# A change to a kernel

A Trainium2 kernel in raw Bass. Each change is traced through the code before it is run; then its result is given, and at the end why.

## The inputs

From the reference program:

~~~python
D_MODEL = 2048
BATCH = 1
SEQ = 256
DEPTH = 2
DEC_BATCH = 8
DEC_SEQ = 1
PAST_LEN = 256
PAGE_SIZE = 128
N_EVEN = (DEPTH + 1) // 2
N_ODD = DEPTH // 2
BLOCK = 128
SB_HEADS = 8
SB_HEAD_DIM = D_MODEL // 16
SB_W = SB_HEADS * SB_HEAD_DIM
SB_BIAS_INIT = -6.0
RET_HEADS = 8
RET_DK = D_MODEL // 16
RET_DV = 2 * RET_DK
RET_QK_W = RET_HEADS * RET_DK
RET_V_W = RET_HEADS * RET_DV
RET_ROPE_BASE = 10000.0
AB_IN = 3 * SB_W + 2 * RET_QK_W + 2 * RET_V_W
AB_OUT = SB_W + RET_V_W
SSM_EXPAND = 2
SSM_D_INNER = SSM_EXPAND * D_MODEL
SSM_HEAD_DIM = 64
SSM_HEADS = SSM_D_INNER // SSM_HEAD_DIM
SSM_GROUPS = 8
SSM_HPG = SSM_HEADS // SSM_GROUPS
SSM_D_STATE = 128
SSM_CONV = 4
SSM_CONV_DIM = SSM_D_INNER + 2 * SSM_GROUPS * SSM_D_STATE
SSM_IN = SSM_D_INNER + SSM_CONV_DIM + SSM_HEADS
D_FF = 11 * D_MODEL // 4
FFN_CONV = 3
LN_EPS = 1e-5
NORM_EPS = 1e-5
DN_ALPHA = (2 * DEPTH) ** 0.25
DN_BETA = (8 * DEPTH) ** -0.25
~~~

The reference program's inputs, by name, type and shape:

~~~text
x_prompt: float32 [1, 256, 2048]
x_sample: float32 [8, 1, 2048]
cache_k: float32 [1, 20, 128, 8, 128]
cache_v: float32 [1, 20, 128, 8, 128]
page_table: int32 [8, 2]
state_ret: float32 [1, 8, 8, 128, 256]
state_ssm: float32 [1, 8, 64, 64, 128]
state_ssm_conv: float32 [1, 8, 3, 6144]
state_ffn_conv: float32 [2, 8, 2, 11264]
ln1_g: float32 [2, 2048]
ln1_b: float32 [2, 2048]
ln2_g: float32 [2, 2048]
ln2_b: float32 [2, 2048]
w_in_ab: float32 [1, 2048, 9216]
w_out_ab: float32 [1, 3072, 2048]
sb_bias: float32 [1, 8]
w_in_ssd: float32 [1, 2048, 10304]
conv_w_ssd: float32 [1, 4, 6144]
conv_b_ssd: float32 [1, 6144]
dt_bias: float32 [1, 64]
a_log: float32 [1, 64]
d_skip: float32 [1, 64]
norm_w_ssd: float32 [1, 4096]
w_out_ssd: float32 [1, 4096, 2048]
w_up: float32 [2, 2048, 11264]
conv_w_ffn: float32 [2, 3, 11264]
conv_b_ffn: float32 [2, 11264]
w_down: float32 [2, 5632, 2048]
~~~

## The kernel

This version passes the check below. Parts that the changes do not touch are left out, as marked.

~~~python
from contextlib import ExitStack
import math
import numpy as np
import concourse.bass as bass
from concourse import mybir
F32 = mybir.dt.float32
F32R = mybir.dt.float32r
I32 = mybir.dt.int32
ALU = mybir.AluOpType
ACT = mybir.ActivationFunctionType
AX = mybir.AxisListType
P = 128
D = 2048
SEQ = 256
NB = 8
T = SEQ + NB
KT = D // P
# ... lines 18 to 23 left out
FF = 11 * D // 4
FT = FF // P
SSM_IN = 2 * D
# ... lines 27 to 38 left out
CK = 4
CN = 4
CW = CK * CN * P
WARM = 12
NRAW = 6
NHI = 4
XB = KT // CK
# ... lines 46 to 58 left out
class Step:
    def __init__(self, base, reg=None):
        self.base, self.reg = base, reg
    def at(self, times, plus):
        fixed = self.base * times + plus
        return fixed if self.reg is None else self.reg * times + fixed
    def next(self):
        return Step(self.base + 1, self.reg)
class Phase:
    def __init__(self, name, iters, panels, kc, ring, turn=0, raw_turn=0):
        self.name, self.iters, self.panels, self.kc, self.ring = name, iters, panels, kc, ring
        self.body, self.turn, self.raw_turn = panels * kc, turn, raw_turn
    def raw(self, j):
        return raw_slot(j, self.body, self.raw_turn)
    def hi(self, j):
# ... lines 74 to 76 left out
def plan():
# ... lines 78 to 85 left out
    raw, hi = [], []
    for ph in phases:
# ... lines 88 to 91 left out
        for _ in range(ph.iters):
            raw += [ph.raw(j) for j in range(ph.body)]
            hi += [ph.hi(j) for j in range(ph.body)]
# ... lines 95 to 99 left out
    def previous(slots):
        last, out = {}, []
        for n, s in enumerate(slots):
            out.append(last.get(s, -1))
            last[s] = n
        return out
    return {ph.name: ph for ph in phases}, phases, c, uses, previous(raw), previous(hi)
# ... lines 107 to 127 left out
def att_uses():
# ... lines 129 to 139 left out
    order = sorted(at, key=at.get)
    assert len(set(at.values())) == len(order)
    return at, {use: n for n, use in enumerate(order)}
# ... lines 143 to 153 left out
def misc_uses():
    order = []
    for j in range(64):
        for n in range(4):
            g, r = slot_of(j, n)
            if (j, n) == (2, 0):
                order.append(("tok", 0))
            if r == YT_AT and 1 <= g:
                order.append(("yt", g - 1))
            if r == HS_AT and 0 <= g:
                order.append(("hs", g))
            if r == bt_at(g) and -1 <= g < G - 1:
                order.append(("bt", g + 1))
            if r == CB_AT and -1 <= g < G - 1:
                order.append(("cb", g + 1))
            if r == st_at(g) and -1 <= g < G - 1:
                order.append(("st", g + 1))
            if r in XT_AT and -1 <= g < G - 1:
                order.append(("xt", 2 * (g + 1) + XT_AT.index(r)))
            if r == LAST_YT and g == G - 1:
                order.append(("yt", g))
            kind, gz = ended(j, 2)
            if kind == "z" and n == 2:
                order.append(("zs", gz))
    order.append(("zs", G - 1))
    return {use: n for n, use in enumerate(order)}
# ... lines 180 to 218 left out
    put("sinq", sin)
    put("cosk", cos * np.float32(SCALE))
    put("sink", sin * np.float32(SCALE))
    gap = (query - key).astype(np.float64)
    put("decay", np.concatenate([np.where(gap >= 0, g ** np.maximum(gap, 0), 0.0) for g in GAMMA], 1))
    put("tend", np.stack([g ** (255.0 - (ch * 128 + j)) for g in GAMMA for ch in range(2)], 1))
    return c
PARAM = {}
def param_layout():
    at = 0
    for name, width in (("lng", 4 * KT), ("lnb", 4 * KT), ("sbias", H), ("sbrow", 2), ("fcw", DEPTH * 3 * 2 * FT),
                        ("fcb", DEPTH * 2 * FT), ("scw", 4 * CT), ("scb", CT), ("dskip", XST),
                        ("normw", XST), ("dtb", 1), ("alog", 1)):
        PARAM[name] = (at, at + width)
        at += width
    return at
PARAM_W = param_layout()
OUT_SHAPES = {
    "y": (P, KT, T), "kv": (P, 2 * H, T), "retp": (P, H, 256), "rets": (NB, P, H * 256),
    "ssmp": (P, XST, P), "ssms": (4 * G, P, 1024),
    "sconv": (P, CT, 11), "sconv_old": (P, CT, 2, NB), "fconv": (DEPTH, P, 2 * FT, 10),
    "fconv_old": (DEPTH, P, 2 * FT, NB),
}
# ... lines 242 to 248 stand in the diff
    "ring_in0", "ring_in1", "ring_in2", "ring_out0", "ring_out1", "ring_out2", "rot_c", "rot_done",
    "hb_full", "hb_free", "ret_out0", "ret_out1", "stk_zero", "stk_hi", "rs_km", "ob_full", "rs_new",
    "reads_zero", "qd_zero", "qd_set", "rs_y", "ysr_in", "rn_sq", "rn_half", "rn_inv", "rn_a",
    "sb_na", "sb_e", "sb_L", "sb_lf", "sb_m", "sb_arg", "sb_cap", "sb_w",
    "zq_zero", "zq_set", "page_used", "pg_a", "pg_d", "pg_turn", "wt_in", "wz_zero", "wz_set", "yrow_in",
    "yrow_turn", "ya_in", "gr_gated",
    "dt_raw", "dt_a", "dt_c", "cum_out", "cd_out", "cd_in", "sel_in", "decay_in0", "decay_in1",
    "state_in0", "state_in1", "state_in2", "state_out0", "state_out1", "state_out2", "state_aged", "state_new",
    "state_read", "xds_out", "dts_zero", "xbc_in0", "xbc_in1", "ys_zero", "ys_copied", "ys_skip", "cz_zero", "cz_set",
    "head_gap", "head_e", "head_w", "pair_heads", "pair_y", "ssmp_out", "misc_full", "misc_free",
    "z_gated", "z_sq", "z_half", "z_inv", "z_normed",
)
def build(nc, d):
    ctx = ExitStack()
    def sb(name, shape, dt=F32):
        return ctx.enter_context(nc.sbuf_tensor(name, shape, dt))
    def sem(name):
        return ctx.enter_context(nc.semaphore(name))
    with ctx:
        with nc.sbuf_tensor("lo", [P, NRAW, CW], F32R) as lo:
            pass
        raw = sb("raw", [P, NRAW, CW])
        x_ = sb("x", [P, KT * T])
        xh = sb("xh", [P, KT, T], F32R)
        xl = sb("xl", [P, KT, T], F32R)
        pj = sb("pj", [P, AB_TILES * T])
        with nc.sbuf_tensor("hi_plain", [P, NHI, CW], F32) as hi_plain:
            pass
        hi = sb("hi", [P, NHI, CW], F32R)
# ... lines 278 to 284 left out
        lsum = sb("lsum", [P, T])
# ... lines 286 to 298 left out
        def carve(tensor, at, *shape):
# ... lines 300 to 303 left out
            elif len(shape) == 3:
# ... lines 305 to 314 left out
        acc = [ctx.enter_context(nc.psum_tensor(f"acc{n}", [P, 512], F32)) for n in range(4)]
        aux = [ctx.enter_context(nc.psum_tensor(f"aux{n}", [P, 512], F32)) for n in range(4)]
        raw_end, hi_end = raw[:, NRAW - 1, :], hi_plain[:, NHI - 1, :]
        raw_endr, hi_endr = lo[:, NRAW - 1, :], hi[:, NHI - 1, :]
        outer, reads, att, heads = aux
        ring = [carve(x_, 1024 * n, 1024)[0] for n in range(3)]
        unit = [v.rearrange("p (h e) -> p h e", h=4) for v in ring]
        page = [v.rearrange("p (h e) -> p h e", h=H) for v in ring]
# ... lines 323 to 382 left out
        zinv = lsum
        banks_y, _, bank_ys, misc = aux
        LP = AB_TILES - 8
        lsq = pt[:, LP:LP + 8, :]
        lone = [pt[:, (FT if l == 1 else LP + CK):(FT if l == 1 else LP + CK) + CN, :] for l in range(4)]
        ldel2 = [pt[:, LP + (5 if l == 1 else 2), :] for l in range(4)]
        lvar = [pt[:, LP + (6 if l == 1 else 3), :] for l in range(4)]
        FIRST = (XB - 1) * CK
# ... lines 391 to 404 left out
        R = {n: sem(n) for n in SIGNALS}
# ... lines 406 to 408 left out
        def load_chunk(eng, ph, i, j):
# ... lines 410 to 412 left out
            if ph.name in ("out_ab", "out_ssd") and i.reg is None and ph.raw(j) == NRAW - 1:
# ... lines 414 to 421 left out
        def hi_wait(ph, i, j):
            if i.reg is None:
# ... lines 424 to 428 left out
            if back is None:
                return None
            if i.reg is not None:
                back = min(back, ph.chunk0 + i.base * ph.body + j)
            return i.at(ph.body, ph.chunk0 + j + 1 - back)
        def split_hi(act, ph, i, j, src):
# ... lines 435 to 437 left out
            if w is not None:
                act.wait_ge(used, w)
            if ph.ring:
                kc, s = j % ph.kc, j % 4
                act.activation(xh[:, CK * s:CK * s + CK, :], src[:, CK * kc:CK * kc + CK, :], ACT.Copy)
            act.activation(hi[:, ph.hi(j), :], raw[:, r, :], ACT.Copy).then_inc(hi_done, 1)
        def split_lo(dve, ph, i, j, src):
            dve.wait_ge(hi_done, i.at(ph.body, ph.chunk0 + j + 1))
            if ph.ring:
                kc, s = j % ph.kc, j % 4
                dve.tensor_tensor(xl[:, CK * s:CK * s + CK, :], src[:, CK * kc:CK * kc + CK, :],
                                  xh[:, CK * s:CK * s + CK, :].bitcast(F32), ALU.subtract)
            r = ph.raw(j)
            dve.tensor_tensor(lo[:, r, :], raw[:, r, :], hi[:, ph.hi(j), :].bitcast(F32),
                              ALU.subtract).then_inc(lo_done, 1)
        def split_loop(eng, ph, split, src, evac, first=0, end=None, led=0, follow=None, mid=None, front=None,
                       early=None, skip=0, late=None, taps_first=False):
            end = ph.iters if end is None else end
            if first == 0:
                for j in range(led, min(LOOK, ph.body * ph.iters)):
                    split(eng, ph, Step(0), j, src)
            def body(i, last, front=None):
                since = Step(i.base - first, i.reg)
                for j in range(ph.body):
                    n = j + LOOK
                    ends = j % ph.kc == ph.kc - 1 and not (last and j == ph.body - 1)
                    if early is not None and ends:
                        early(eng, ph, i, j // ph.kc, since.at(ph.panels, j // ph.kc))
                    first_body = i.reg is None and i.base == 0
                    if first_body and j < skip:
                        pass
                    elif taps_first and first_body and j == ph.kc - 1:
                        pass
                    elif n < ph.body:
                        split(eng, ph, i, n, src)
                    elif not last:
                        split(eng, ph, i.next(), n - ph.body, src)
                    elif follow is not None:
                        follow(n - ph.body)
                    if last and mid is not None:
                        mid(j)
                    if front is not None:
                        front(j)
                    if late is not None and first_body:
                        late(j)
                    if taps_first and first_body and j == ph.kc - 1:
                        evac(eng, ph, i, 0, since.at(ph.panels, 0), lambda: split(eng, ph, i, n, src))
                    elif j % ph.kc == ph.kc - 1:
                        evac(eng, ph, i, j // ph.kc, since.at(ph.panels, j // ph.kc))
            stop = end - 1 if end == ph.iters else end
            if front is not None:
                body(Step(0), False, front)
                if stop > 1:
                    with eng.Fori(0, stop - 1) as r:
                        body(Step(1, r), False)
            elif skip:
                body(Step(0), False)
                if stop > 1:
                    with eng.Fori(0, stop - 1) as r:
                        body(Step(1, r), False)
            elif stop - first > 1:
                with eng.Fori(0, stop - first) as r:
                    body(Step(first, r), False)
            elif stop > first:
                body(Step(first), False)
            if end == ph.iters:
                body(Step(end - 1), True)
        def wait_acc(eng, ph, i, pb, n):
            if n < 3:
                eng.wait_ge(acc_done, i.at(3 * ph.panels, ph.acc0 + 3 * pb + n + 1))
            else:
                eng.wait_ge(used, i.at(ph.body, ph.chunk0 + pb * ph.kc + ph.kc))
        def products(pe, ph, split=None, side=None, front=None, inner=None):
            def body(i, last=False, front=None):
                for j in range(ph.body):
                    pb, kc = j // ph.kc, j % ph.kc
                    pe.wait_ge(lo_done, i.at(ph.body, ph.chunk0 + j + 1))
# ... lines 515 to 548 stand in the diff
            elif whole:
                with pe.Fori(0, whole) as r:
                    body(Step(0, r))
            if side is not None:
                body(Step(whole), True)
        @block.sync
        def _(sp):
            for ph in ORDER:
                for j in range(ph.body):
                    if ph.name == "ab" and j < XB:
                        part = slice(CK * T * j, CK * T * (j + 1))
                        sp.dma_start(x_[:, part], d["x"][:, part]).then_inc(R[f"x_in{j}"], 16)
                    load_chunk(sp, ph, Step(0), j)
                if ph.iters > 1:
                    with sp.Fori(0, ph.iters - 1) as r:
                        for j in range(ph.body):
                            load_chunk(sp, ph, Step(1, r), j)
        @block.gpsimd
        def _(pool):
            pool.memset(vstk[0:96, :].bitcast(F32), 0.0).then_inc(R["stk_zero"], 1)
            pool.memset(kstk[0:96, :].bitcast(F32), 0.0).then_inc(R["stk_zero"], 1)
            for q in range(XB):
                pool.wait_ge(R[f"x_in{q}"], 16)
            pool.dma_start(cons[:, :], d["const"][:, 0:2 * P]).then_inc(R["consts_in"], 16)
# ... lines 573 to 584 left out
            pool.wait_ge(R["x_lo"], XB)
# ... lines 586 to 740 left out
            for q in range(XB):
                pool.wait_ge(R["ln_a"], 3 * KT + CK * (q + 1))
                part = slice(CK * T * q, CK * T * (q + 1))
                pool.dma_start(d["y"][:, part], x_[:, part]).then_inc(R["y_out"], 16)
            pool.wait_ge(R["y_out"], 16 * XB)
# ... lines 746 to 748 left out
        def _(act):
# ... lines 750 to 752 left out
            def conv_base(w, bias, dst, silu, spill=False):
                def evac(eng, ph, i, pb, q):
                    for n in range(CN):
# ... lines 756 to 759 left out
                        a(dst(q, n), acc[n][:, 0:T], ACT.Identity, bias=col(bias), scale=col(w))\
                            .then_inc(R["conv_base"], 1)
                        if spill:
                            eng.wait_ge(R["conv_done"], ch + 1)
                            a(stage[:, n, :], acc[n][:, 0:T], ACT.Copy).then_inc(drained, 1)
# ... lines 765 to 774 left out
            def x_high(q):
                act.wait_ge(R[f"x_in{q}"], 16)
                a(xh[:, CK * q:CK * q + CK, :], x[:, CK * q:CK * q + CK, :], ACT.Copy).then_inc(R["x_hi"], CK)
            def att_ready(*use):
                act.wait_ge(R["att_full"], ATT[use] + 1)
            def copy_tile(p, n, name, i):
# ... lines 781 to 783 left out
                a(pt[:, AB_TILE[name] + 4 * i + n, :], acc[n][:, 0:T], ACT.Copy).then_inc(drained, 1)
            def gate_tile(p, n, i):
# ... lines 786 to 790 left out
                a(stage[:, n, :], acc[n][:, 0:T], ACT.Silu).then_inc(drained, 1)
            def ret_keys(h):
# ... lines 793 to 796 left out
                for c in range(2):
                    ins = a(ktw[:, c, :], att[:, c * P:c * P + P], ACT.Identity, scale=tend[:, h, c:c + 1])
# ... lines 799 to 832 left out
            def ret_squares(h):
# ... lines 834 to 837 left out
                a(stage[:, 2 * (h % 2):2 * (h % 2) + 2, :], pt[:, VR + 2 * h:VR + 2 * h + 2, :], ACT.Square)\
                    .then_inc(R["rn_sq"], 1)
            def ret_inverse(h):
# ... lines 841 to 843 left out
                a(zinv[:, :], att[:, 0:T], ACT.Ln, bias=eps_col, scale=1.0 / 256).then_inc(R["att_free"], 1)
                act.wait_ge(R["att_free"], ATT["rn", h] + 1)
                a(zinv[:, :], zinv[:, :], ACT.Exp, scale=-0.5).then_inc(R["rn_inv"], 1)
            def sb_z(h):
# ... lines 848 to 850 left out
                a(sbz[h % 2], att[:, 0:384], ACT.Identity, bias=par_of("sbias")[:, h:h + 1], scale=SCALE)\
# ... lines 852 to 872 left out
            for j in range(ab.body):
                for n in range(CN):
# ... lines 875 to 881 left out
                    if n == 0:
                        if j + LOOK < XB:
# ... lines 884 to 886 left out
                        else:
                            k = j + LOOK - ab.body
                            act.wait_ge(R["hb_free"], H + CK * (k + 1))
# ... lines 890 to 922 left out
                    if s == KPAGE_AT[-1] + 1:
# ... lines 924 to 926 left out
                        for c in range(2):
                            o = slice(256 * c, 256 * c + 256)
                            ins = a(pgz[:, o], reads[:, o], ACT.Identity, bias=par_of("sbrow")[:, c:c + 1], scale=SCALE)
# ... lines 930 to 945 left out
            def squares_ln(l, ph):
                def mid(j):
                    k = j - (ph.body - ph.kc)
                    if 1 <= k <= 3:
# ... lines 950 to 953 left out
                        if k == 3:
                            act.wait_ge(R["ln_cen"], 9 * l + 6)
                        if l == 2:
                            act.wait_ge(R["sconv_out"], 32)
                        half = CK if k > 1 else 0
                        a(lsq[:, half:half + CK, :], x[:, CK * (k - 1):CK * k, :], ACT.Square).then_inc(R["ln_sq"], 1)
                return mid
            def biased(l, q):
                act.wait_ge(R["x_lo"], XB * (l + 1) + q + 1)
                for t in range(CK * q, CK * q + CK):
                    a(x[:, t, :], x[:, t, :], ACT.Identity, bias=lnb[:, l, t:t + 1]).then_inc(R["ln_a"], 1)
            def last_biased(l):
                def late(j):
                    if j == 4:
                        biased(l, 2)
                        biased(l, 3)
                return late
            def norm(l):
                if l < 3:
                    split_hi(act, lead[l][2][0], Step(0), 2, None)
                for n in range(CN):
                    if n == 1:
                        a(small[:, 2:3], small[:, 1:2], ACT.Sqrt)
                    act.wait_ge(drained, part_done(l, n))
# ... lines 978 to 983 stand in the diff
                    act.wait_ge(R["ln_norm"], KT * l + CK * q + CK)
                    for t in range(CK * q, CK * q + CK):
                        a(x[:, t, :], x[:, t, :], ACT.Identity, bias=lnb[:, l, t:t + 1], scale=lng[:, l, t:t + 1])\
                            .then_inc(R["ln_a"], 1)
                if l == 3:
                    for q in range(XB):
                        finished(q)
                    return
                split_hi(act, lead[l][3][0], Step(0), 3, None)
                for q in range(XB):
                    for t in range(CK * q, CK * q + CK):
                        act.wait_ge(R["ln_norm"], KT * l + t + 1)
                        a(xh[:, t, :], x[:, t, :], ACT.Identity, bias=lnb[:, l, t:t + 1]).then_inc(R["x_hi"], 1)
                    if q in (1, 2):
                        biased(l, q - 1)
            def no_evac(eng, ph, i, pb, q):
                pass
            def ffn(layer):
                up, down = PHASES[f"up{layer}"], PHASES[f"down{layer}"]
                def silu(q):
                    a(stage[:, 0:2, :], stage[:, 0:2, :], ACT.Silu).then_inc(R["conv_silu"], 1)
                base = conv_base(fcw[:, layer, 2, :], fcb[:, layer, :], lambda q, n: stage[:, n, :], silu)
                def evac(eng, ph, i, pb, q):
                    eng.wait_ge(R["ffn_tile"], q + (layer * (FT // 2) + 1))
                    base(eng, ph, i, pb, q)
                def summed(eng, ph, i, pb, q):
                    if i.reg is None and i.base == 0 and pb == 0:
# ... lines 1011 to 1030 left out
            split_loop(act, PHASES["out_ab"], split_hi, pt, no_evac, led=LOOK, follow=ahead_of(0),
                       mid=squares_ln(0, PHASES["out_ab"]), front=last_gate)
# ... lines 1033 to 1059 left out
            a(wendT[0:NH, :], cumT[0:NH, :], ACT.Exp, bias=cumT[0:NH, SEQ - 1:SEQ], scale=-1.0).then_inc(R["dt_a"], 1)
# ... lines 1061 to 1065 left out
            def conv_tile(j, n, x):
                wait_acc(act, ssd, Step(0), j // 4, n)
                t = (4 + x) * CN + n
                a(pt[:, t, :], acc[n][:, 0:T], ACT.Identity, bias=scb[:, t:t + 1], scale=scw[:, 3, t:t + 1])\
# ... lines 1070 to 1072 left out
                a(stage[:, n, :], acc[n][:, 0:T], ACT.Copy).then_inc(drained, 1)
            def gate_tile(j, n, gz):
# ... lines 1075 to 1077 left out
                a(stage[:, n, :], acc[n][:, 0:T], ACT.Silu).then_inc(drained, 1)
            def head_decay(g, k):
# ... lines 1080 to 1086 left out
                a(e[:, 0:256], c, ACT.Relu, bias=ctok[:, 0, h:h + 1], scale=-1.0)
                a(e[:, 256:384], c[:, P:SEQ], ACT.Relu, bias=ctok[:, 1, h:h + 1], scale=-1.0)\
                    .then_inc(R["head_gap"], 1)
                act.wait_ge(R["head_gap"], h + 1)
                a(e, e, ACT.Exp, scale=-1.0).then_inc(R["head_e"], 1)
            def squares(gz):
                act.wait_ge(R["z_gated"], gz + 1)
                a(stage[:, :, :], pt[:, XS + 4 * gz:XS + 4 * gz + 4, :], ACT.Square).then_inc(R["z_sq"], 1)
            def inverse(gz):
# ... lines 1096 to 1098 left out
                a(zinv[:, :], misc[:, 0:T], ACT.Ln, bias=eps_col, scale=1.0 / 512).then_inc(R["misc_free"], 1)
                act.wait_ge(R["misc_free"], MISC["zs", gz] + 1)
                a(zinv[:, :], zinv[:, :], ACT.Exp, scale=-0.5).then_inc(R["z_inv"], 1)
            xs_norm = pt[:, XS:XS + XST, :]
            for j in range(ssd.body):
                for n in range(CN):
# ... lines 1105 to 1110 left out
                    if n == 0:
                        if j + LOOK < ssd.body:
                            split_hi(act, ssd, Step(0), j + LOOK, None)
                        else:
                            k = j + LOOK - ssd.body
                            act.wait_ge(R["z_normed"], CK * (k + 1))
# ... lines 1117 to 1156 left out
            split_loop(act, PHASES["out_ssd"], split_hi, xs_norm, no_evac, led=LOOK,
                       follow=ahead_of(2), mid=squares_ln(2, PHASES["out_ssd"]), front=last_inverse)
# ... lines 1159 to 1162 left out
        def _(dve):
            tt, ts, stt = dve.tensor_tensor, dve.tensor_scalar, dve.scalar_tensor_tensor
            def no_evac(eng, ph, i, pb, q):
                pass
            def x_low(n, q):
                dve.wait_ge(R["x_hi"], KT * n + CK * q + CK)
                k = slice(CK * q, CK * q + CK)
                tt(xl[:, k, :], x[:, k, :], xh[:, k, :].bitcast(F32), ALU.subtract).then_inc(R["x_lo"], 1)
            def tiles(eng, ph, i, pb, q, which):
                for n in which:
# ... lines 1173 to 1175 left out
                    stt(v, v, ALPHA, acc[n][:, 0:T], ALU.mult, ALU.add).then_inc(drained, 1)
            def first_tiles(eng, ph, i, pb, q):
                tiles(eng, ph, i, pb, q, range(2))
            def residual(l):
                def evac(eng, ph, i, pb, q):
                    if isinstance(q, int) and q == XB - 1:
                        for n in range(CN):
# ... lines 1183 to 1186 left out
                            tt(v, v, acc[n][:, 0:T], ALU.add).then_inc(drained, 1)
# ... lines 1188 to 1191 left out
                    for n in range(CN):
                        eng.wait_ge(drained, i.at(4 * ph.panels, 4 * (ph.panel0 + pb) + 4 + n + 1))
                        eng.wait_ge(R["ln_sum"], q * CN + (13 * l + n + 1))
                        t = q * CN + n
                        v = x[:, t, :] if isinstance(t, int) else x[:, bass.ds(t, 1), :].rearrange("p a n -> p (a n)")
                        tt(lsum[:, :], lsum[:, :], v, ALU.add).then_inc(R["ln_sum"], 1)
                return evac
            def shift(l, ph):
                def mid(j):
                    k = j - (ph.body - ph.kc)
                    every = lsum[:, :].unsqueeze(1).to_broadcast([P, CK, T])
                    if k == 0:
                        dve.wait_ge(R["ln_mean"], l + 1)
                        ts(lsum[:, :], aux[0][:, 0:T], -1.0 / (FIRST * P), None, ALU.mult).then_inc(R["ln_cen"], 1)
                        dve.wait_ge(R["ln_cen"], 9 * l + 1)
                        dve.wait_ge(drained, 4 * (ph.panel0 + ph.panels * ph.iters - 1) + 4)
                        for q in range(XB - 1):
                            v = x[:, CK * q:CK * q + CK, :]
                            tt(v, v, every, ALU.add).then_inc(R["ln_cen"], 1)
                        v = x[:, FIRST:KT, :]
                        stt(v, v, ALPHA, every, ALU.mult, ALU.add).then_inc(R["ln_cen"], 1)
                    if k in (2, 3):
                        dve.wait_ge(R["ln_sq"], 7 * l + k)
                        if k == 3:
                            dve.wait_ge(R["ln_cen"], 9 * l + 6)
                        tt(lsq[:, 0:CK, :], lsq[:, 0:CK, :], lsq[:, CK:2 * CK, :], ALU.add).then_inc(R["ln_cen"], 1)
                    if k == 4:
                        dve.wait_ge(R["ln_cen"], 9 * l + 7)
                        tt(lsq[:, 0:2, :], lsq[:, 0:2, :], lsq[:, 2:4, :], ALU.add).then_inc(R["ln_cen"], 1)
                        dve.wait_ge(R["ln_cen"], 9 * l + 8)
                        tt(lsq[:, 0, :], lsq[:, 0, :], lsq[:, 1, :], ALU.add).then_inc(R["ln_cen"], 1)
                return mid
            def clear_sum(l):
                if l:
                    dve.wait_ge(R["ln_a"], KT * l)
                dve.memset(lsum[:, :], 0.0).then_inc(R["ln_sum"], 1)
            def taps(w, sums, new, tap0, conv0, dst, width, after, spill=False):
                def evac(eng, ph, i, pb, q, between=None):
# ... lines 1230 to 1235 left out
                    def head(n):
# ... lines 1237 to 1241 left out
                        tt(y[:, SEQ:T], y[:, SEQ:T], row(sums, n), ALU.add)
                    def tap(n, k, after):
# ... lines 1244 to 1246 left out
                        ins = stt(y[:, k:SEQ], h[:, 0:SEQ - k], one(w[:, width - 1 - k, :], n), y[:, k:SEQ],
                                  ALU.mult, ALU.add)
# ... lines 1249 to 1256 left out
                    else:
                        source = acc
# ... lines 1259 to 1262 left out
                    if between is not None:
# ... lines 1264 to 1269 left out
            dve.memset(lsum[:, :], 0.0).then_inc(R["warm_set"], 1)
            for n in range(4):
                dve.memset(acc[n][:, :], 0.0).then_inc(drained, 1)
# ... lines 1273 to 1276 left out
            def rotate(m):
# ... lines 1278 to 1285 left out
                tt(turned, sin, att[:, 0:T], ALU.mult).then_inc(R["att_free"], 1)
                tt(tile, tile, cos, ALU.mult).then_inc(R["rot_c"], 1)
                dve.wait_ge(R["att_free"], ATT["rot", m] + 1)
                dve.wait_ge(R["rot_c"], m + 1)
                tt(tile, tile, turned, ALU.add).then_inc(R["rot_done"], 1)
            def ret_decay(h):
# ... lines 1292 to 1295 left out
                tt(gp, gamma[h % 2], att[:, 0:384], ALU.mult).then_inc(R["att_free"], 1)
            def stack_low(f, k):
                if k == 0:
                    dst, src = kstk[64:64 + NB, :], kstk[0:NB, :]
                else:
                    o = slice(512 * (k - 1), 512 * k)
# ... lines 1302 to 1304 left out
            def key_of(u):
# ... lines 1306 to 1310 left out
                ts(ktm[u % 2][0:72, :], kstk[0:72, :].bitcast(F32), sel[0:72, 384 + u % NB:385 + u % NB], None,
                   ALU.mult).then_inc(R["rs_km"], 1)
# ... lines 1313 to 1320 left out
            def renew(u, x):
                dve.wait_ge(R[f"ring_in{u % 3}"], 16 * (u // 3 + 1))
                dve.wait_ge(R["ob_full"], 2 * u + x + 1)
                for k in range(2 * x, 2 * x + 2):
                    v = unit[u % 3][:, k, :]
                    stt(v, v, float(GAMMA[4 * (u // NB) + k]), outer[:, (k % 2) * 256:(k % 2) * 256 + 256],
                        ALU.mult, ALU.add).then_inc(R["rs_new"], 1)
# ... lines 1328 to 1334 left out
            def ret_half(h):
                dve.wait_ge(R["rn_sq"], h + 1)
                o = 2 * (h % 2)
                tt(stage[:, o, :], stage[:, o, :], stage[:, o + 1, :], ALU.add).then_inc(R["rn_half"], 1)
            def ret_normed(h):
                dve.wait_ge(R["rn_inv"], h + 1)
                v = pt[:, VR + 2 * h:VR + 2 * h + 2, :]
                tt(v, v, zinv[:, :].unsqueeze(1).to_broadcast([P, 2, T]), ALU.mult).then_inc(R["rn_a"], 1)
            def sb_neg(h):
# ... lines 1344 to 1346 left out
                stt(sbe[h % 2], sbz[h % 2], -1.0, sbz[h % 2], ALU.mult, ALU.min).then_inc(R["sb_na"], 1)
            def sb_fail(h):
                zs, e = sbz[h % 2], sbe[h % 2]
                dve.wait_ge(R["sb_L"], h + 1)
                stt(e, zs, 0.0, e, ALU.max, ALU.add).then_inc(R["sb_lf"], 1)
                dve.wait_ge(R["mask_in"], 32)
                dve.wait_ge(R["sb_lf"], h + 1)
                tt(e, e, mask, ALU.mult).then_inc(R["sb_m"], 1)
# ... lines 1355 to 1375 left out
            def gated(i):
# ... lines 1377 to 1379 left out
                tt(v, v, stage[:, :, :], ALU.mult).then_inc(R["gr_gated"], 1)
# ... lines 1381 to 1385 left out
            for j in range(ab.body):
                for n in range(CN):
# ... lines 1388 to 1431 left out
                    if s == KPAGE_AT[-1] + 2:
                        dve.wait_ge(R["pg_a"], 1)
                        stt(pge, pgz, -1.0, pgz, ALU.mult, ALU.min).then_inc(R["pg_d"], 1)
                    if s == KPAGE_AT[-1] + 4:
                        dve.wait_ge(R["pg_a"], 3)
                        stt(pge, pgz, 0.0, pge, ALU.max, ALU.add).then_inc(R["pg_d"], 1)
                        dve.wait_ge(R["pg_d"], 2)
                        for c in range(2):
                            o = slice(256 * c, 256 * c + 256)
                            dve.tensor_tensor_scan(wt[:, o], one_col.to_broadcast([P, 256]), pge[:, o], 0.0,
                                                   ALU.mult, ALU.add).then_inc(R["pg_d"], 1)
                        dve.wait_ge(R["pg_d"], 4)
                        tt(pgz, pgz, wt, ALU.subtract).then_inc(R["pg_d"], 1)
                        dve.wait_ge(R["pg_d"], 5)
                        ts(pgz, pgz, 0.0, None, ALU.min).then_inc(R["pg_d"], 1)
                    if s == PAGE_BACK:
                        dve.wait_ge(R["yrow_turn"], 1)
                        for c in range(2):
                            src = outer[:, c * P:c * P + P].rearrange("p (h b) -> p h b", b=32)[:, :, 0:NB]
                            dve.tensor_copy(pt[:, QA + 4 * c:QA + 4 * c + 4, SEQ:T], src).then_inc(R["ya_in"], 1)
                    if j and j % 4 == 0 and AB_PANELS[j // 4 - 1][0] == "gr" and n == 2:
                        gated(AB_PANELS[j // 4 - 1][1])
                    if n == 3:
                        if j + LOOK < XB:
                            x_low(0, j + LOOK)
                        if j + LOOK < ab.body:
                            split_lo(dve, ab, Step(0), j + LOOK, None)
                        else:
                            split_lo(dve, PHASES["out_ab"], Step(0), j + LOOK - ab.body, pt)
            gated(3)
            def ahead_of(l):
                def follow(j):
                    if l < 3:
                        ph, k = lead[l][j]
                        split_lo(dve, ph, Step(0), k, None)
                return follow
            def norm(l):
# ... lines 1469 to 1477 stand in the diff
                def group(q):
                    return slice(CK * q, CK * q + CK)
# ... lines 1480 to 1487 stand in the diff
                    stt(x[:, t, :], x[:, t, :], lng[:, l, t:t + 1], lvar[l], ALU.mult, ALU.mult)\
                        .then_inc(R["ln_norm"], 1)
                def low_tile(t):
                    dve.wait_ge(R["x_hi"], KT * (l + 1) + t + 1)
                    ins = stt(xl[:, t, :], x[:, t, :], lnb[:, l, t:t + 1], xh[:, t, :].bitcast(F32), ALU.add, ALU.subtract)
                    if t < CK - 1:
# ... lines 1494 to 1515 stand in the diff
                        low_tile(t - 1)
                    low_tile(CK * q + CK - 1)
            def ffn(layer):
                up, down = PHASES[f"up{layer}"], PHASES[f"down{layer}"]
                dve.wait_ge(R["ffn_state_in"], 16 * (layer + 1))
                for k, o in ((0, fsum), (1, ftmp)):
                    w = fcw[:, layer, k, :].unsqueeze(2).to_broadcast([P, 2 * FT, NB])
                    tt(o, fst[:, :, k, :], w, ALU.mult).then_inc(R["ffn_sum"], 1)
                dve.wait_ge(R["ffn_sum"], 3 * layer + 2)
                tt(fsum, fsum, ftmp, ALU.add).then_inc(R["ffn_sum"], 1)
                dve.wait_ge(R["ffn_sum"], 3 * layer + 3)
                def product(eng, ph, i, pb, q):
                    eng.wait_ge(R["conv_silu"], q + (conv_silu0[layer] + 1))
                    v = pt[:, 2 * q:2 * q + 2, :] if isinstance(q, int) else pt[:, bass.ds(q * 2, 2), :]
                    tt(v, stage[:, 0:2, :], stage[:, 2:4, :], ALU.mult).then_inc(R["ffn_tile"], 1)
                ev = taps(fcw[:, layer], fsum, fnew, tap0[layer], 4 * conv_silu0[layer],
                          lambda q, n: stage[:, n, :], 3, product)
                def to_down(j):
                    dve.wait_ge(R["ffn_tile"], layer * (FT // 2) + 1 + 2 * LOOK)
                    split_lo(dve, down, Step(0), j, pt)
                split_loop(dve, up, split_lo, None, ev, led=LOOK, follow=to_down, skip=2, taps_first=True)
                dve.wait_ge(R["ffn_tile"], (layer + 1) * (FT // 2) + 1)
                clear_sum(2 * layer + 1)
                l = 2 * layer + 1
# ... lines 1540 to 1550 left out
            tt(ssum, sst[:, :, 0, :], wb(0), ALU.mult).then_inc(R["ssd_sum"], 1)
            for k in (1, 2):
                tt(stmp, sst[:, :, k, :], wb(k), ALU.mult).then_inc(R["ssd_sum"], 1)
                dve.wait_ge(R["ssd_sum"], 2 * k)
                tt(ssum, ssum, stmp, ALU.add).then_inc(R["ssd_sum"], 1)
# ... lines 1556 to 1569 left out
            stt(dte[0:NH, :], r_, -1.0, r_, ALU.mult, ALU.min).then_inc(R["dt_c"], 1)
            dve.wait_ge(R["dt_a"], 3)
            stt(dtT[0:NH, :], r_, 0.0, dte[0:NH, :], ALU.max, ALU.add).then_inc(R["dt_c"], 1)
            dve.wait_ge(R["dt_c"], 2)
            ts(dA[0:NH, :], dtT[0:NH, :], acol[0:NH, :], -1.0, ALU.mult, ALU.mult).then_inc(R["dt_c"], 1)
            dve.wait_ge(R["dt_c"], 3)
            dve.tensor_tensor_scan(cumT[0:NH, :], one_col[0:NH, :].to_broadcast([NH, SEQ]), dA[0:NH, 0:SEQ], 0.0,
                                   ALU.mult, ALU.add).then_inc(R["dt_c"], 1)
# ... lines 1578 to 1580 left out
            tt(wendT[0:NH, :], wendT[0:NH, :], dtT[0:NH, 0:SEQ], ALU.mult).then_inc(R["dt_c"], 1)
# ... lines 1582 to 1594 left out
            def conv_tile(p, n, x):
# ... lines 1596 to 1600 left out
                tt(y[:, SEQ:T], y[:, SEQ:T], ssum[:, t, :], ALU.add)
                for k in range(1, 4):
                    if k > 1:
                        dve.wait_ge(R["conv_tap"], tap0["ssd"] + 2 * t + k - 1)
                    stt(y[:, k:SEQ], h[:, 0:SEQ - k], scw[:, 3 - k, t:t + 1], y[:, k:SEQ], ALU.mult, ALU.add)\
                        .then_inc(R["conv_tap"] if k < 3 else R["conv_done"], 1)
            def weights(g, k):
# ... lines 1608 to 1612 left out
                tt(wsb[h % 2], esb[h % 2], cbm, ALU.mult).then_inc(R["head_w"], 1)
            def age(g, b):
# ... lines 1615 to 1618 left out
                tt(v, v, cdbc[:, 8 * g:8 * g + 8, b].unsqueeze(2).to_broadcast([P, 8, HD]), ALU.mult)\
                    .then_inc(R["state_aged"], 1)
            def renew(g, b):
# ... lines 1622 to 1625 left out
                stt(v, xbc[b % 2], pt[:, BM + g, SEQ + b:SEQ + b + 1], v, ALU.mult, ALU.add)\
                    .then_inc(R["state_new"], 1)
            def pair_out(g, p):
# ... lines 1629 to 1631 left out
                stt(v, v, dskip[:, n:n + 1], banks_y[:, 0:SEQ], ALU.mult, ALU.add).then_inc(R["pair_y"], 1)
            def sample_out(g):
                xs_s = pt[:, XS + 4 * g:XS + 4 * g + 4, SEQ:T]
                tt(xs_s, xs_s, dskip[:, 4 * g:4 * g + 4].unsqueeze(2).to_broadcast([P, 4, NB]), ALU.mult)\
# ... lines 1636 to 1638 left out
                tt(xs_s, xs_s, misc[:, 0:P].rearrange("p (t b) -> p t b", b=32)[:, :, 0:NB], ALU.add)\
                    .then_inc(R["misc_free"], 1)
            def inputs(g, c):
                dve.wait_ge(R["misc_full"], MISC["xt", 2 * g + c] + 1)
                src = misc[:, :].rearrange("p (h e) -> p h e", e=HD)
                for o, f in ((xdt, dtok), (xw, wend)):
                    ins = tt(o[:, c, :].rearrange("p (h e) -> p h e", e=HD),
                             f[:, c, 8 * g:8 * g + 8].unsqueeze(2).to_broadcast([P, 8, HD]), src, ALU.mult)
                ins.then_inc(R["misc_free"], 1)
            def gated(gz):
# ... lines 1649 to 1652 left out
                tt(v, v, stage[:, :, :], ALU.mult).then_inc(R["z_gated"], 1)
            def halves(gz):
                dve.wait_ge(R["z_sq"], gz + 1)
                tt(stage[:, 0:2, :], stage[:, 0:2, :], stage[:, 2:4, :], ALU.add).then_inc(R["z_half"], 1)
                dve.wait_ge(R["z_half"], 2 * gz + 1)
                tt(stage[:, 0, :], stage[:, 0, :], stage[:, 1, :], ALU.add).then_inc(R["z_half"], 1)
            def normed(gz):
                dve.wait_ge(R["z_inv"], gz + 1)
                for t in range(4 * gz, 4 * gz + 4):
                    v = pt[:, XS + t, :]
                    stt(v, v, normw[:, t:t + 1], zinv[:, :], ALU.mult, ALU.mult).then_inc(R["z_normed"], 1)
            dskip, normw = par_of("dskip"), par_of("normw")
            xs_norm = pt[:, XS:XS + XST, :]
            for j in range(ssd.body):
                for n in range(CN):
# ... lines 1668 to 1681 left out
                    if r == CB_AT and -1 <= g < G - 1:
# ... lines 1683 to 1687 left out
                        tt(cbm, misc[:, 0:384], tri, ALU.mult).then_inc(R["misc_free"], 1)
# ... lines 1689 to 1693 left out
                    if r == st_at(g) and -1 <= g < G - 1:
# ... lines 1695 to 1697 left out
                        tt(xtmp[0:104, :].rearrange("p (h e) -> p h e", e=HD),
                           dts[0:104, g + 1, :].unsqueeze(2).to_broadcast([104, 2, HD]),
                           misc[0:104, 0:P].rearrange("p (h e) -> p h e", e=HD), ALU.mult).then_inc(R["misc_free"], 1)
# ... lines 1701 to 1733 left out
            split_loop(dve, PHASES["out_ssd"], split_lo, xs_norm, residual(2), early=first_tiles, led=LOOK,
                       follow=ahead_of(2), mid=shift(2, PHASES["out_ssd"]), front=last_norm)
# ... lines 1736 to 1739 left out
        def _(pe):
# ... lines 1741 to 1941 left out
            for _ in range(WARM):
                mm(aux[3][:, 0:T], lsum[:, 0:P], lsum[:, :], start=True, stop=True)
            products(pe, PHASES["ab"], 0, ab_side)
            def norm_side(l, ph):
                def total(n):
                    pe.wait_ge(drained, part_done(l, n))
                    m = mm(aux[1][:, 0:T], ones, x[:, FIRST + n, :], start=n == 0, stop=n == CN - 1)
                    if n == CN - 1:
                        m.then_inc(R["ln_total"], 1)
                def square_sum(n):
                    pe.wait_ge(R["ln_sq"], 7 * l + 3 + n + 1)
                    m = mm(aux[2][:, 0:T], ones, lone[l][:, n, :], start=False, stop=n == CN - 1)
                    if n == CN - 1:
                        m.then_inc(R["ln_qsum"], 1)
                def side(j, n):
                    k = j - (ph.body - ph.kc)
                    if k == 0 and n == 1:
                        pe.wait_ge(R["ln_sum"], 13 * (l + 1))
                        mm(aux[0][:, 0:T], ones, lsum[:, :], start=True, stop=True).then_inc(R["ln_mean"], 1)
                    if k == ph.kc - 1 and n == 1:
                        pe.wait_ge(R["ln_cen"], 9 * l + 9)
                        mm(aux[2][:, 0:T], ones, lsq[:, 0, :], start=True, stop=False)
                    if k == ph.kc - 1 and n == 2:
                        total(0)
                        square_sum(0)
                    if k == ph.kc - 1 and n == 3:
                        for t in (2, 3):
                            total(t)
                            square_sum(t)
                        if l < 3:
                            for _ in range(WARM):
                                mm(aux[3][:, 0:2 * P], ones, cons[:, :], start=True, stop=True)
                def inner(j, n, k):
                    if j == ph.body - 1 and n == 3 and k == 2:
                        total(1)
                        square_sum(1)
                return {"side": side, "inner": inner}
# ... lines 1979 to 1984 left out
            for k in range(KT):
                w = slice(k * P, k * P + P)
                s, r = dt.hi(0), dt.raw(0)
                mm(misc[:, 0:T], hi[:, s, w], xh[:, k, :], start=k == 0, stop=False)
                mm(misc[:, 0:T], hi[:, s, w], xl[:, k, :], start=False, stop=False)
                m = mm(misc[:, 0:T], lo[:, r, w], xh[:, k, :], start=False, stop=k == KT - 1)
# ... lines 1991 to 1993 left out
            def token_turns():
                pe.wait_ge(R["dt_c"], 5)
                for c in range(2):
                    t = slice(c * P, c * P + P)
# ... lines 1998 to 2033 left out
            def group_state(g):
                misc_turn("hs", g)
                for t in range(4):
                    o = slice(t * P, t * P + P)
# ... lines 2038 to 2099 left out
            products(pe, PHASES["out_ssd"], None, front=last_group, **norm_side(2, PHASES["out_ssd"]))
# ... lines 2101 to 2105 left out
def chunks(w, panels_of, kc):
    k, n = w.shape
    v = w.reshape(k // (CK * P), CK, P, n // (CN * P), CN * P)
    return v.transpose(3, 0, 2, 1, 4).reshape(-1, P, CW)
def kernel(**inputs):
# ... lines 2111 to 2123 left out
    dt_w = np.zeros((D, P), f32)
# ... lines 2125 to 2207 left out
~~~

## The check

Each version is built for the chip and then run in the instruction-level simulator with its race detector on. The run must end, and the outputs must be finite and agree with the reference within bounds. A version can fail by a data race, a semaphore race, a deadlock, NaN or inf, wrong values, a read of memory that it has not written, or a refusal by the build. The simulator fills memory that was never written with NaN and refuses most reads of bytes that still belong to an earlier tile.

## Change 1, to the kernel above

~~~diff
--- before.py
+++ after.py
@@ -242,7 +242,7 @@
 SIGNALS = (
     "consts_in", "conv_base", "conv_done", "conv_silu", "conv_tap",
     "ffn_out", "ffn_state_in", "ffn_sum", "ffn_tile", "kv_out", "ln_a", "ln_cen",
-    "ln_delta", "ln_fin", "ln_mean", "ln_norm", "ln_qsum", "ln_sq", "ln_sqrt", "ln_sum", "ln_total", "ln_var",
+    "ln_del2", "ln_delta", "ln_fin", "ln_mean", "ln_norm", "ln_qsum", "ln_sq", "ln_sqrt", "ln_sum", "ln_total", "ln_var",
     "pages_in", "sconv_in", "sconv_out", "small_set", "warm_set",
     "ssd_sum", "x_back", "x_first", "x_hi", "x_in0", "x_in1", "x_in2", "x_in3", "x_lo", "x_out", "y_out",
     "att_full", "att_free", "trig_in", "att_in", "gamma_in0", "gamma_in1", "mask_in",
@@ -515,34 +515,40 @@
                     s, r = ph.hi(j), ph.raw(j)
                     if pb == 0 and split is not None and (kc or not split):
                         pe.wait_ge(R["x_lo"], XB * split + kc + 1)
-                    for n in range(CN):
-                        if kc == 0:
+                    behind_norm = bool(split) and i.reg is None and j == 0
+                    order = [(n, k) for n in range(CN) for k in range(CK)]
+                    if behind_norm:
+                        order = [(n, k) for k in range(CK) for n in range(CN)]
+                    for n, k in order:
+                        if kc == 0 and k == 0:
                             pe.wait_ge(drained, i.at(4 * ph.panels, 4 * (ph.panel0 + pb) + n + 1))
-                        for k in range(CK):
-                            a = (j % 4 if ph.ring else kc) * CK + k
-                            w = slice((k * CN + n) * P, (k * CN + n + 1) * P)
-                            out = acc[n][:, 0:T]
-                            if j == 0 and n == 0 and split:
-                                if k < CK - 1:
-                                    pe.wait_ge(R["x_first"], (CK - 1) * (split - 1) + k + 1)
-                                else:
-                                    pe.wait_ge(R["x_lo"], XB * split + 1)
-                            pe.matmul(out, hi[:, s, w], xh[:, a, :], start=kc == 0 and k == 0, stop=False)
-                            pe.matmul(out, hi[:, s, w], xl[:, a, :], start=False, stop=False)
-                            m = pe.matmul(out, lo[:, r, w], xh[:, a, :], start=False,
-                                          stop=kc == ph.kc - 1 and k == CK - 1)
-                            if last and inner is not None:
-                                inner(j, n, k)
+                        a = (j % 4 if ph.ring else kc) * CK + k
+                        w = slice((k * CN + n) * P, (k * CN + n + 1) * P)
+                        out = acc[n][:, 0:T][:, ::-1]
+                        if behind_norm and n == 0:
+                            if k < CK - 1:
+                                pe.wait_ge(R["x_first"], (CK - 1) * (split - 1) + k + 1)
+                            else:
+                                pe.wait_ge(R["x_lo"], XB * split + 1)
+                        xh_k, xl_k = xh[:, a, :][:, ::-1], xl[:, a, :][:, ::-1]
+                        pe.matmul(out, hi[:, s, w], xh_k, start=kc == 0 and k == 0, stop=False)
+                        pe.matmul(out, hi[:, s, w], xl_k, start=False, stop=False)
+                        m = pe.matmul(out, lo[:, r, w], xh_k, start=False,
+                                      stop=kc == ph.kc - 1 and k == CK - 1)
+                        if last and inner is not None:
+                            inner(j, n, k)
+                        if k < CK - 1:
+                            continue
                         if n < 3 and kc == ph.kc - 1:
                             m.then_inc(acc_done, 1)
-                        elif n == 3:
+                        elif n == CN - 1:
                             m.then_inc(used, 1)
                         if last:
                             side(j, n)
                         if front is not None:
                             front(j, n)
             whole = ph.iters - (side is not None)
-            if front is not None:
+            if front is not None or split:
                 body(Step(0), False, front)
                 with pe.Fori(0, whole - 1) as r:
                     body(Step(1, r))
@@ -978,6 +984,8 @@
                     if n == 0:
                         act.wait_ge(R["ln_cen"], 9 * l + 9)
                     a(lone[l][:, n, :], x[:, FIRST + n, :], ACT.Square).then_inc(R["ln_sq"], 1)
+                act.wait_ge(R["ln_total"], l + 1)
+                a(ldel2[l], aux[1][:, 0:T], ACT.Square, scale=1.0 / D).then_inc(R["ln_del2"], 1)
                 act.wait_ge(R["ln_var"], l + 1)
                 a(lvar[l], lvar[l], ACT.Sqrt, bias=eps_col).then_inc(R["ln_sqrt"], 1)
                 def finished(q):
@@ -1469,9 +1477,8 @@
                 total = aux[1][:, 0:T]
                 dve.wait_ge(R["ln_total"], l + 1)
                 ts(lsum[:, :], total, -1.0 / D, None, ALU.mult).then_inc(R["ln_delta"], 1)
-                dve.wait_ge(R["ln_delta"], 2 * l + 1)
-                tt(ldel2[l], lsum[:, :], lsum[:, :], ALU.mult).then_inc(R["ln_delta"], 1)
-                dve.wait_ge(R["ln_delta"], 2 * l + 2)
+                dve.wait_ge(R["ln_delta"], l + 1)
+                dve.wait_ge(R["ln_del2"], l + 1)
                 dve.wait_ge(R["ln_qsum"], l + 1)
                 stt(lvar[l], aux[2][:, 0:T], 1.0 / D, ldel2[l], ALU.mult, ALU.subtract).then_inc(R["ln_var"], 1)
                 every = (lambda v: v.unsqueeze(1).to_broadcast([P, CK, T]))
@@ -1480,8 +1487,10 @@
                 def center(q):
                     v = x[:, group(q), :]
                     tt(v, v, every(lsum[:, :]), ALU.add).then_inc(R["ln_fin"], 1)
+                def center_tile(t):
+                    tt(x[:, t, :], x[:, t, :], lsum[:, :], ALU.add).then_inc(R["ln_fin"], 1)
                 def scaled(q):
-                    dve.wait_ge(R["ln_fin"], 5 * l + (q + 2 if q else 1))
+                    dve.wait_ge(R["ln_fin"], fin + (q + 2 if q else 1))
                     v = x[:, group(q), :]
                     tt(v, v, every(lvar[l]), ALU.mult).then_inc(R["ln_norm"], CK)
                 def scale_tile(t):
@@ -1494,22 +1503,32 @@
                         ins.then_inc(R["x_first"], 1)
                     elif t % CK == CK - 1:
                         ins.then_inc(R["x_lo"], 1)
-                center(0)
+                fin = 8 * l
+                if l == 3:
+                    center(0)
+                else:
+                    center_tile(0)
                 dve.wait_ge(R["ln_sqrt"], l + 1)
                 dve.reciprocal(lvar[l], lvar[l]).then_inc(R["ln_fin"], 1)
-                dve.wait_ge(R["ln_fin"], 5 * l + 2)
+                dve.wait_ge(R["ln_fin"], fin + 2)
                 if l == 3:
                     scaled(0)
                     for q in range(1, XB):
                         center(q)
                         scaled(q)
                     return
-                for q in range(XB):
+                scale_tile(0)
+                for t in range(1, CK):
+                    center_tile(t)
+                    low_tile(t - 1)
+                    dve.wait_ge(R["ln_fin"], fin + 2 + t)
+                    scale_tile(t)
+                low_tile(CK - 1)
+                for q in range(1, XB):
                     if q == XB - 1:
                         split_lo(dve, lead[l][3][0], Step(0), 3, None)
-                    if q:
-                        center(q)
-                        dve.wait_ge(R["ln_fin"], 5 * l + q + 2)
+                    center(q)
+                    dve.wait_ge(R["ln_fin"], fin + CK + 1 + q)
                     scale_tile(CK * q)
                     for t in range(CK * q + 1, CK * q + CK):
                         scale_tile(t)
~~~

### Trace

1. The diff, in order.
   - `SIGNALS` gains `ln_del2`.
   - `products`: the n/k loops become one `order` list. It is k-major only for `behind_norm` (truthy `split`, `i.reg is None`, `j == 0`). `out`, `xh` and `xl` are taken with `[:, ::-1]`. The `x_first`/`x_lo` waits hang on `behind_norm and n == 0`.
   - The peeled-first-body branch is now also taken for a truthy `split`.
   - ACT `norm`: a Square from `aux[1]` into `ldel2[l]`, increments `ln_del2`.
   - DVE `norm`: its own square is dropped, and `ln_delta` goes from 2 to 1 per l.
   - DVE `norm`: `center_tile`, `fin = 8 * l`, and a per-tile pipeline for group 0 when l < 3.

2. Loop order. For a plain chunk the list is (0,0),(0,1),(0,2),(0,3),(1,0) and so on, as before. The increments sit after `if k < CK - 1: continue`, so each n reaches them once, at k = 3. `used` rises once per chunk at n = 3. `acc_done` rises for n = 0..2 when `kc == ph.kc - 1`. For `behind_norm` the order is k=0 with n=0,1,2,3, then k=1. The four chains live in `acc0`..`acc3`, each `[P, 512]` F32, one 2 KiB bank apiece. The Trainium skill (PSUM page) limits what a start flag clears to its own bank, so four open chains do not clear one another.

3. Waits in that order. At k=0, n=0..3 each wait for `drained` up to its own count. Can the earlier wait for n=3 form a cycle? The last residual drains and the shift come before `ln_total`, so these counts precede the norm's output. No cycle. Before tile k of group 0, PE waits `x_first >= 3*(split-1)+k+1` for k=0,1,2 and `x_lo >= 4*split+1` for k=3. n=1..3 at the same k follow n=0 on the same queue and are covered.

4. Peeled loop. For `ab`, `split` is 0, falsy: `whole` is 0, and the only body is `body(Step(0), True)`, as before. For an up phase without side, `whole = iters`: one body with `Step(0)`, then `Fori(0, whole - 1)` with `Step(1, r)` covers 1..iters-1. In the Fori `i.reg` is set, so the j=0 waits vanish, but PE has already met them. A phase with truthy `split`, a side and one iteration would take this branch with `whole` at 0 and open `Fori(0, -1)`. The calls for the up phases and for `ssd` are left out. The `dt` product reads all 16 tiles of `xh`/`xl` with no per-tile wait printed; whether `ssd` passes a split cannot be read.

5. Reversed operands. Column c of the output view is T-1-c, and the moving operand is reversed likewise, so each product lands in its old column. All three matmuls of a k use the same reversed output. The footprint is 0:264 of the bank, within 512 words. A step of -1 is a signed element step; the skill names steps of +1 or -1 for VectorE and states no prohibition for a matmul operand. The partition dimension is untouched. F32R operands keep their dtype and size. Whether the builder takes a negative slice is the residual doubt.

6. ACT Square: who owns `ldel2[l]`? With `lsq` at LP..LP+7, `ldel2` is LP+2 (LP+5 for l = 1). DVE's last read of `lsq[2:4]` is the add giving `ln_cen` 9l+8; ACT waited 9l+9 at n=0. For l = 1, tile LP+5 was last read by the adds at k=2,3, also before 9l+9. `lone` sits at LP+4..LP+7, or at FT..FT+3 for l=1, so it does not overlap `ldel2`. DVE reads after `ln_del2 >= l+1`. The value is (total/D)^2, as before. ACT issues `lone` squares first, so PE's `square_sum` and `ln_total` can finish: no cycle.

7. Does the Square meet another reader of `aux[1]`? DVE waits `ln_total >= l+1` and reads `aux[1]` in `ts(lsum, total, ...)`; ACT waits the same value and reads the same bank and partitions. Nothing orders the two. The bytes are only read, so there is no data race in values. However, the Trainium skill (PSUM page) says that ScalarE and VectorE reads of one bank and quadrant at once raise a collision on silicon, reads included. A checker that follows that rule would flag this; one that tests only pairs with a write would not. The open question is the detector's scope.

8. PE's next write to `aux[1]`: ACT's read completes before `ln_del2`, DVE waits for it before `ln_var`, and all group outputs to PE come later. So the write is ordered after both reads.

9. `ln_fin` counts. For l < 3: `center_tile(0)` 1, reciprocal 2, `center_tile(1..3)` 3,4,5, `center(1..3)` 6,7,8. The stride 8 matches. Waits: fin+2 before `scale_tile(0)`; fin+2+t = 3,4,5 before tiles 1..3; fin+CK+1+q = 6,7,8 for q=1..3. For l = 3, fin = 24: `center(0)` 25, reciprocal 26, `scaled(0)` waits 25 after DVE has waited 26, `center(1)` 27 and `scaled(1)` waits 27, last 29. All agree. `ln_delta` is now one per l, waited at l+1.

10. Group 0 by hand. `scale_tile(0)` gives `ln_norm` 16l+1; ACT writes `xh` tile 0 and raises `x_hi` 16(l+1)+1. DVE issues `center_tile(1)`, then `low_tile(0)` waits that value, `x_first` rises; tile 1 is scaled after fin+3. Last, `low_tile(3)` raises `x_lo`. Three `x_first` and one `x_lo`, as PE expects. ACT's step needs only `ln_norm` t+1, already issued, and `split_hi` of lead chunk 3 precedes as before. In-place `biased(l, 0)` waits `x_lo`, so it follows all four `low_tile` reads.

11. Center reads of `x`: ACT's Squares and PE's `total` over tiles 12..15 finish before `ln_qsum`/`ln_total`, which DVE has waited. `lsum` is read after `ln_delta`. These close.

12. Weighing. Counts, waits and tile ownership hold. The riskiest access is the unordered pair of reads of `aux[1]`: no byte is written between them, and the next write is ordered by `ln_del2`, though a strict bank rule would make it a conflict. Behind it stand the negative step and the unprinted `ssd` call. The forecast is a pass with a substantial chance of a bank conflict.

Verdict before the run: it passes the check (chance of passing: 60 in 100).

### Result

The version failed with a data race.

~~~text
PsumBankConflict: PSUM bank conflict (core 0): Activation READ(aux1) and the earlier DVE READ(aux1) both use PSUM bank 5, partitions 0-31, and nothing orders them: the earlier instruction is DVE instruction #403 and engine Activation is only synchronized with DVE instructions through #402.
Prior Instruction I-6273 : DVE TensorScalarPtr wait:S[ln_total]>=1 out=[dt.float32@lsum_set:[[264, 128], [1, 264]]] in=[dt.float32@aux1_set:[[512, 128], [1, 264]], -0.00048828125] op0=AluOpType.mult reverse0=False op1=AluOpType.bypass reverse1=False apply_transpose=False is_tensor_scalar_addr=False is_scalar_tensor_tensor=False is_tensor_tensor_scan=False negate_second_output=False  update:S[ln_delta]++1
Current Instruction I-2891 : ACT Activation wait:S[ln_total]>=1 out=[dt.float32@pj_set+13200:[[14784, 128], [1, 264]]] in=[dt.float32@aux1_set:[[512, 128], [1, 264]], 0, 0.00048828125, 0] func=ActivationFunctionType.Square  update:S[ln_del2]++1
~~~

## Trying a fix

Step 7 found it: ACT's Square (I-2891) and DVE's `ts` (I-6273) both read `aux[1]`, bank 5, behind `ln_total` >= 1. ACT must wait for `ln_delta`. Step 4's branch with `whole` at 0 is guarded too, since `ssd` likely has a side and one iteration.

~~~diff
--- before.py
+++ after.py
@@ -549,5 +549,5 @@
                             front(j, n)
             whole = ph.iters - (side is not None)
-            if front is not None or split:
+            if front is not None or (split and whole):
                 body(Step(0), False, front)
                 with pe.Fori(0, whole - 1) as r:
@@ -985,5 +985,5 @@
                         act.wait_ge(R["ln_cen"], 9 * l + 9)
                     a(lone[l][:, n, :], x[:, FIRST + n, :], ACT.Square).then_inc(R["ln_sq"], 1)
-                act.wait_ge(R["ln_total"], l + 1)
+                act.wait_ge(R["ln_delta"], l + 1)
                 a(ldel2[l], aux[1][:, 0:T], ACT.Square, scale=1.0 / D).then_inc(R["ln_del2"], 1)
                 act.wait_ge(R["ln_var"], l + 1)
~~~

DVE raises `ln_delta` once per norm, after its `aux[1]` read, so ACT's read follows both that read and the matmuls behind `ln_total`. DVE's `ts` needs nothing from `ln_del2`, so no cycle arises, and the next increment follows `ln_del2`. The guard changes nothing when `whole` is positive. The remaining risk is a hidden fault in the reversed operands, the new chunk order or left-out lines, which leaves a pass likely but not certain. Chance of passing: 82 in 100.

The patched version passed the check.

The pass confirms that ordering ACT's Square behind DVE's `ts` by `ln_delta` cures the conflict; the patched version was not run on a chip. The Square stays on ACT, and only the overlap of the two `aux[1]` reads is given up. The guard `(split and whole)` rests on a guess at the left-out `ssd` call, which the try marks as likely.

## Why change 1 failed

The PSUM page of the Trainium skill gives the deciding rule: two engines must not use one bank and quadrant at once, two reads included. Before the change DVE alone read `aux[1]` here and squared its own copy in `lsum`, so the bank had only one engine reading it.

A chip would be exposed too: the page reports a collision error, status 1004, and mostly wrong data in colliding reads when the two overlap in time.

The trace in hindsight. Step 7 found the exact pair, gave the page's rule with reads included, and then left "the detector's scope" open. Step 12 weighed it down with "no byte is written between them", although the cited page needs no write for a collision. The page was available before the run, so the unordered pair should have decided the forecast. The page adds that colliding reads return wrong data, so "no data race in values" in step 7 gives no comfort on silicon.

Step 8 holds: the next PE write is ordered behind the ACT read through `ln_del2`. That says nothing about the order of the two reads between themselves, yet step 12 used it as support. The doubt of step 5 about `[:, ::-1]` is settled for this builder and check, since the patched version keeps those lines. Step 4's doubt about the `ssd` call is not settled by the patched version, which also guards that branch. The counts of step 9 recount correctly.

To carry over. When a change gives a PSUM bank a second reader on another engine, look for a wait that orders the two reads; two waits on the same producer count do not, and ScalarE and VectorE reads of one bank and quadrant conflict without any write.
